# A change to a kernel

A Trainium2 kernel in raw Bass. Each change is traced through the code before it is run; then its result is given, and at the end why.

## The inputs

From the reference program:

~~~python
D_MODEL = 1024
BATCH = 1
SEQ = 256
DEPTH = 2
MEM_LEN = 256
CONV_DIM = 512
CONV_WIDTH = 3
MLA_HEADS = 8
QK_NOPE_DIM = 64
QK_ROPE_DIM = 32
V_HEAD_DIM = 64
Q_RANK = 384
KV_RANK = 256
ROPE_BASE = 10000.0
Q_BLOCK = 128
XATTN_HEADS = 4
XATTN_HEAD_DIM = D_MODEL // XATTN_HEADS
N_EXPERTS = 64
TOP_K = 8
N_GROUPS = 8
TOPK_GROUPS = 4
EXPERT_DIM = 256
SHARED_DIM = 256
ROUTE_SCALE = 2.5
LN_EPS = 1e-5
RMS_EPS = 1e-6
DEEPNORM_ALPHA = (2 * DEPTH) ** 0.25
DEEPNORM_BETA = (8 * DEPTH) ** -0.25
IN_SPLIT_SIZES = (CONV_DIM, CONV_DIM, CONV_DIM, Q_RANK, KV_RANK, QK_ROPE_DIM, D_MODEL, D_MODEL)
IN_DIM = 3 * CONV_DIM + Q_RANK + KV_RANK + QK_ROPE_DIM + 2 * D_MODEL
kernel_name = 'hybrid_conv_mla_memxattn_moe_deepnorm'
~~~

The reference program's inputs, by name, type and shape:

~~~text
x: float32 [1, 256, 1024]
mem: float32 [1, 256, 1024]
positions: int32 [1, 256]
w_in: float32 [2, 1024, 4256]
w_conv: float32 [2, 3, 1, 512]
w_conv_out: float32 [2, 512, 1024]
q_norm: float32 [2, 384]
w_uq: float32 [2, 384, 768]
kv_norm: float32 [2, 256]
w_uk: float32 [2, 256, 512]
w_uv: float32 [2, 256, 512]
w_attn_out: float32 [2, 512, 1024]
w_mix_out: float32 [2, 1024, 1024]
ln1_g: float32 [2, 1024]
ln1_b: float32 [2, 1024]
w_xq: float32 [2, 1024, 1024]
w_xk: float32 [2, 1024, 1024]
w_xv: float32 [2, 1024, 1024]
w_xo: float32 [2, 1024, 1024]
ln2_g: float32 [2, 1024]
ln2_b: float32 [2, 1024]
w_router: float32 [2, 1024, 64]
router_bias: float32 [2, 64]
w_gate: float32 [2, 64, 1024, 256]
w_up: float32 [2, 64, 1024, 256]
w_down: float32 [2, 64, 256, 1024]
ws_gate: float32 [2, 1024, 256]
ws_up: float32 [2, 1024, 256]
ws_down: float32 [2, 256, 1024]
ln3_g: float32 [2, 1024]
ln3_b: float32 [2, 1024]
~~~

## The kernel

This version passes the check below. Parts that the changes do not touch are left out, as marked.

~~~python
from contextlib import ExitStack
import numpy as np
import concourse.bass as bass
from concourse import mybir
ALU = mybir.AluOpType
ACT = mybir.ActivationFunctionType
AX_X = mybir.AxisListType.X
F32 = mybir.dt.float32
F32R = mybir.dt.float32r
I32 = mybir.dt.int32
P = 128
D_MODEL = 1024
SEQ = 256
DEPTH = 2
MEM_LEN = 256
CONV_DIM = 512
CONV_WIDTH = 3
HEADS = 8
NOPE = 64
ROPE = 32
HALF_ROPE = ROPE // 2
QK = NOPE + ROPE
V_DIM = 64
# ... lines 24 to 27 left out
X_DIM = D_MODEL // X_HEADS
EXPERTS = 64
TOP_K = 8
GROUPS = 8
TOP_GROUPS = 4
EXPERT_DIM = 256
# ... lines 34 to 36 left out
ALPHA = (2 * DEPTH) ** 0.25
MLA_SCALE = QK ** -0.5
X_SCALE = X_DIM ** -0.5
TT = SEQ // P
KC = D_MODEL // P
BANK = 512
SLOT = KC * BANK
RING = 6
UNITS = 8
# ... lines 46 to 59 stand in the diff
FAR = 1e4
TAKEN = 3e30
IN_B, IN_C, IN_H = 0, CONV_DIM, 2 * CONV_DIM
IN_Q = 3 * CONV_DIM
IN_KV = IN_Q + Q_RANK
# ... lines 65 to 72 left out
WORK = 4
# ... lines 74 to 78 left out
SETUP_USES = 1
BANK_USES = [len(range(b, n_jobs, WORK)) for b in range(WORK)]
def job(stage, i=0):
# ... lines 82 to 84 left out
LOADS = ["xk0", "cq", "ckv_uv", "c", "h", "b", "uq_uk", "ga0", "ga1", "gb0", "gb1", "conv_out", "attn_out",
         "mix0", "mix1", "xk1", "xq0", "xq1", "xv0", "xv1", "xo0", "xo1", "shared", "down_router"]
DENSE_USES = len(LOADS) // RING
# ... lines 88 to 97 left out
def build_trunk(nc, x, mem, positions, w_in, w_conv, w_conv_out, q_norm, w_uq, kv_norm, w_uk, w_uv,
                w_attn_out, w_mix_out, ln1_g, ln1_b, w_xq, w_xk, w_xv, w_xo, ln2_g, ln2_b,
                w_router, router_bias, w_gate, w_up, w_down, ws_gate, ws_up, ws_down, ln3_g, ln3_b, out):
    with ExitStack() as ctx:
        def sb(name, shape, dt=F32):
            return ctx.enter_context(nc.sbuf_tensor(name, shape, dt))
        def sem(name):
            return ctx.enter_context(nc.semaphore(name))
        ring = sb("ring", [P, RING, SLOT])
        memT = sb("memT", [P, KC, MEM_LEN])
# ... lines 108 to 112 left out
        earlier = sb("earlier", [P, P])
        ident_r = sb("ident_r", [P, P], F32R)
# ... lines 115 to 141 left out
        with (nc.sbuf_tensor("X", [P, TT, D_MODEL], F32) as X, nc.sbuf_tensor("XT", [P, KC, SEQ], F32) as XT,
              nc.sbuf_tensor("arena", [P, 20 * 1024], F32) as arena):
# ... lines 144 to 150 left out
        x_lo = sb("x_lo", [P, TT, D_MODEL], F32R)
        x_hi = sb("x_hi", [P, TT, D_MODEL], F32R)
        K = 1024
        KEYS = 2 * K
# ... lines 155 to 176 left out
        S = view(6 * K, HEADS, 3 * P)
# ... lines 178 to 185 left out
        xkT = arena[:, 0:KEYS].rearrange("p (c m) -> p c m", c=KC)
        xkT_own = view(2 * K, KC // 2, MEM_LEN)
        xV_ahead = arena[:, 0:K].rearrange("p (t d) -> p t d", t=TT)
# ... lines 189 to 218 left out
        unit = [ring[:, u, :] if u < RING else ahead[:, u - RING, :] for u in range(UNITS)] + [arena[:, 0:SLOT]]
# ... lines 220 to 226 left out
        work = [ctx.enter_context(nc.psum_tensor(f"work{b}", [P, BANK], F32)) for b in range(WORK)]
        moe_sum = [ctx.enter_context(nc.psum_tensor(f"moe_sum{b}", [P, BANK], F32)) for b in range(4)]
# ... lines 229 to 243 left out
        memory_filled = sem("memory_filled")
        memory_taken = sem("memory_taken")
        slot_loaded = [sem(f"slot_loaded{s}") for s in range(UNITS + 1)]
# ... lines 247 to 251 left out
        x_hi_ready = sem("x_hi_ready")
# ... lines 253 to 280 left out
        gated_ready = sem("gated_ready")
# ... lines 282 to 285 left out
        gather_filled = [sem("gather_filled_a"), sem("gather_filled_b")]
        gather_ready = [sem("gather_ready_a"), sem("gather_ready_b")]
# ... lines 288 to 293 left out
        def alone(eng, s, value):
            eng.wait_ge(s, value)
            eng.sem_inc(passed, 1)
        def ordered(eng, s):
            n, last = [0], [None]
            def step(ins):
                n[0] += 1
                last[0] = (s, n[0])
                return ins.then_inc(s, 1)
            def tell(ins, semaphore, value):
                last[0] = (semaphore, value)
                return ins.then_inc(semaphore, 1)
# ... lines 306 to 308 left out
            def settle():
                if last[0]:
                    eng.wait_ge(*last[0])
# ... lines 312 to 317 left out
        def wait_filled(eng, l, stage, i=0):
            b, n = job(stage, i)
            eng.wait_ge(filled[b], l * BANK_USES[b] + n)
            return work[b]
        def wait_taken(eng, l, stage, count=None, first=0):
            last = {}
            for i in range(first, JOBS[stage] if count is None else first + count):
                b, n = job(stage, i)
                last[b] = n
            for b, n in last.items():
                eng.wait_ge(taken[b], l * BANK_USES[b] + n)
        def in_halves(q, j):
            return q < 3 if j == 0 else q >= BATCH if j is None else False
        def gathers_on(j):
            return j is not None and j < LONG_BODIES - 1
        def in_ring(l, n):
# ... lines 334 to 342 stand in the diff
            if j is None:
                return m % UNITS, m // UNITS + 1
            n = order_of(l, j, m)
            return in_ring(l, n), uses_of(l, n)
        def units_used(u, l, base, body, j):
            if u == UNITS:
                return l * (LONG_ENDS[0] // LONG)
            n = body * RING_USES - l if j is None else base * RING_USES
            return n + (l + 1) * DENSE_USES if u < RING else n + DEPTH
        def snap(eng, value):
# ... lines 353 to 364 stand in the diff
            m2 = mem.rearrange("o s d -> (o s) d")
            sp.sem_inc(slot_loaded[0], 16)
            for t in range(TT):
                sp.dma_start(mem_sb[:, t, :], m2[t * P:(t + 1) * P, :]).then_inc(mem_loaded[t], 16)
            x2 = x.rearrange("o s d -> (o s) d")
            by_feature = {"cq": (IN_Q, Q_RANK), "c": (IN_C, BANK), "h": (IN_H, BANK), "b": (IN_B, BANK),
                          "ga0": (IN_GA, BANK), "ga1": (IN_GA + BANK, BANK),
                          "gb0": (IN_GB, BANK), "gb1": (IN_GB + BANK, BANK)}
            square = {"xk": w_xk, "xq": w_xq, "xv": w_xv}
            def layer_of(w, l):
                return w[bass.ds(l, 1)].rearrange("o k n -> (o k) n")
            def sources(name, l, s):
                if name in by_feature or name[:-1] in square:
                    if name in by_feature:
                        at, n = by_feature[name]
                        w = layer_of(w_in, l)
                    else:
                        n = BANK if l == 0 or name[:-1] == "xq" else BANK // 2
                        at = n * int(name[-1])
                        w = layer_of(square[name[:-1]], l)
                    v = w[:, at:at + n].rearrange("(p k) n -> p k n", k=KC)
                    dst = chunks(s, KC, n)
# ... lines 387 to 395 left out
                if name in ("conv_out", "attn_out"):
                    w = layer_of(w_conv_out if name == "conv_out" else w_attn_out, l)
                    v = w.rearrange("(k p) n -> p k n", p=P)
                    dst = chunks(s, 4, D_MODEL)
                    return [(dst[:, 0:2], v[:, 0:2]), (dst[:, 2:4], v[:, 2:4])]
                if name in ("mix0", "mix1", "xo0", "xo1"):
                    at = BANK * int(name[-1])
                    w = layer_of(w_mix_out if name[:3] == "mix" else w_xo, l)
                    v = w[:, at:at + BANK].rearrange("(k p) n -> p k n", p=P)
                    dst = chunks(s, KC, BANK)
# ... lines 406 to 420 left out
            def wait_read(l, n):
                if LOADS[n] == "down_router":
                    alone(sp, shared_down, l + 1)
                else:
                    b, k = job(*last_job[LOADS[n]])
                    alone(sp, filled[b], l * BANK_USES[b] + k)
            def load_ln(l, g, b, which):
                sp.wait_ge(ln_applied, l * 3 + which + 1)
                for j, w in ((0, g), (1, b)):
                    sp.dma_start(gb[:, j, :], w[bass.ds(l, 1)].rearrange("o d -> (o d)").partition_broadcast(P)
# ... lines 431 to 434 left out
            def wait_unit_read(m, pairs, halves):
                q, part = divmod(m - UNITS, 3)
                if part == 2:
                    alone(sp, down_filled[1], snap(sp, pairs + (q + 1)))
                else:
                    split = q >= 0 and in_halves(q, None)
# ... lines 441 to 453 stand in the diff
                    split = in_halves(q % BODY_PAIRS, q // BODY_PAIRS)
                    alone(sp, gate_up_done, snap(sp, (base + 1) * (2 * BODY_PAIRS) + (2 * q + (part if split else 1) + 1)))
            more, start = sp.alloc_register("sp_rounds"), sp.alloc_register("sp_start")
            base = 0
            for l in range(DEPTH):
                for n, name in enumerate(LOADS):
                    s = n % RING
                    if n < RING:
                        wait_unit_read(UNITS * RING_USES + s, base * BODY_PAIRS, base * (2 * BODY_PAIRS))
                    else:
                        wait_read(l, n - RING)
                    if name == "xq1":
                        load_ln(l, ln1_g, ln1_b, 0)
                    for i, (dst, src) in enumerate(sources(name, l, s)):
                        if l == 0 and n == 0 and i == 0:
                            sp.dma_start(dst, src).then_inc(first_half_loaded, 16)
                        else:
                            sp.dma_start(dst, src).then_inc(slot_loaded[s], 16)
                    if l == 0 and n == 0:
                        sp.dma_start(X[:, :, :], x2.rearrange("(t p) d -> p t d", p=P)).then_inc(x_loaded, 16)
                load_ln(l, ln2_g, ln2_b, 1)
                def load_unit(m, pair_first, j=None, experts=range(2)):
                    u, (q, part) = place_of(l, m, j)[0], divmod(m, 3)
                    for i in experts:
                        dst = unit[u][:, i * SLOT // 2:(i + 1) * SLOT // 2]
                        if part == 2:
                            dst = dst.rearrange("p (k n) -> p k n", k=2)
                            src = e_down[bass.ds(pair_first + i, 1)].rearrange("o p k d -> (o p) k d")
                        elif in_halves(q, j):
                            dst = dst.rearrange("p (e n) -> p e n", e=2)
                            src = (e_gate, e_up)[i][bass.ds(pair_first, 2), :, part * (KC // 2):(part + 1) * (KC // 2), :
                                                    ].rearrange("e p k f -> p e (k f)")
                        else:
                            dst = dst.rearrange("p (k n) -> p k n", k=KC)
                            src = (e_gate, e_up)[i][bass.ds(pair_first + part, 1)].rearrange("o p k f -> (o p) k f")
                        sp.dma_start(dst, src).then_inc(slot_loaded[u], 16)
                first = [l * EXPERTS + 2 * q for q in range(BODY_PAIRS)]
                for m in (0, 1):
                    wait_read(l, len(LOADS) - RING + m)
# ... lines 493 to 498 left out
                alone(sp, filled[b], l * BANK_USES[b] + n)
                load_unit(6, first[2], 0)
                if l > 0:
                    b, n = job("xoT", X_HEADS - 1)
                    alone(sp, filled[b], l * BANK_USES[b] + n)
                    load_unit(UNITS, first[UNITS // 3], 0, (0,))
                for m in (2, 3):
                    wait_read(l, len(LOADS) - RING + m)
                    load_unit(m, first[m // 3], 0)
                load_unit(7, first[2], 0)
                alone(sp, ln_applied, l * 3 + 3)
                load_unit(UNITS, first[UNITS // 3], 0, (1,))
                for m in (4, 5):
                    wait_read(l, len(LOADS) - RING + m)
                    load_unit(m, first[m // 3], 0)
# ... lines 514 to 523 stand in the diff
                    for half in range(2):
                        ks = slice(half * KC // 2, (half + 1) * KC // 2)
                        sp.dma_start(dst[:, ks], src[:, ks]).then_inc(slot_loaded[in_ring(l, n)], 16)
# ... lines 527 to 536 stand in the diff
                sp.reg_mov(start, LONG_BODIES)
                with sp.Fori(0, more) as r:
                    with sp.Fori(start, BODIES) as i:
                        load_body(sp.snap(base + r * BODIES + i), [sp.snap(n) for n in firsts(i)])
                    sp.reg_mov(start, 0)
                    alone(sp, routing_ready, l + 1)
                    sp.reg_load(more, rounds[0:1, bass.ds(l, 1)])
                alone(sp, down_filled[1], snap(sp, (base + LONG_BODIES + 1) * BODY_PAIRS))
                load_ln(l, ln3_g, ln3_b, 2)
                base = sp.value_load(bodies[0:1, l + 1:l + 2], min_val=BODIES * (l + 1), max_val=4 * BODIES * DEPTH)
            out_tiles = out.rearrange("o (t p) d -> p (o t) d", p=P)
            sp.wait_ge(layer_done, 1)
            sp.dma_start(out_tiles[:, 0, :], X[:, 0, :]).then_inc(out_stored, 16)
            for half in range(2):
                cols = slice(half * BANK, (half + 1) * BANK)
                sp.wait_ge(layer_done, half + 2)
                sp.dma_start(out_tiles[:, 1, cols], X[:, 1, cols]).then_inc(out_stored, 16)
            sp.wait_ge(out_stored, 48)
        @block.gpsimd
        def _(pool):
# ... lines 557 to 567 left out
            tell(pool.affine_select(out=ident[:, :], in_=ident[:, :], compare_op=ALU.not_equal, fill=1.0,
                                    base=0, pattern=[[-1, P]], channel_multiplier=1), ident_ready, 1)
            tell(pool.affine_select(out=earlier[:, :], in_=earlier[:, :], compare_op=ALU.is_ge, fill=1.0,
                                    base=0, pattern=[[-1, P]], channel_multiplier=1), consts_ready, 2)
# ... lines 572 to 578 left out
            def inverse_root(dst, src, ready):
                pool.tensor_tensor(dst, src, minus_half[:, :], ALU.pow).then_inc(ready, 1)
            for l in range(DEPTH):
# ... lines 582 to 591 left out
                for c in (0, 2):
                    m = mask[:, c * P:(c + 1) * P]
                    ins = pool.affine_select(out=m, in_=m, compare_op=ALU.is_ge, fill=MASKED,
                                             base=0, pattern=[[-1, P]], channel_multiplier=1)
                    if c == 0:
                        step(ins)
                    else:
                        ins.then_inc(mask_ready, 1)
# ... lines 600 to 602 left out
                def apply_norm(which, t):
# ... lines 604 to 606 left out
                    step(pool.tensor_tensor(X[:, t, :], XN[:, t, :], gb[:, 0, :], ALU.mult))
                    settle()
                    ins = pool.tensor_tensor(X[:, t, :], X[:, t, :], gb[:, 1, :], ALU.add)
                    if t == TT - 1:
                        ins.then_inc(ln_applied, 1)
                    elif which == 1:
                        ins.then_inc(first_applied, 1)
                    else:
                        step(ins)
                for which in range(2):
                    for t in range(TT):
                        root(which, t)
# ... lines 619 to 625 stand in the diff
                if l < DEPTH - 1:
                    for t in range(TT):
                        apply_norm(2, t)
                restart()
        @block.tensor
        def _(pe):
            seen = {}
            def wait_stages(l, *stages):
                last = {}
                for stage in stages:
                    for i in range(JOBS[stage]):
                        b, n = job(stage, i)
                        last[b] = max(n, last.get(b, 0))
                for b, n in last.items():
# ... lines 640 to 648 left out
            def close_job(mm, stage, i=0):
                mm.then_inc(filled[job(stage, i)[0]], 1)
            def wait_load(uses, name):
                n = LOADS.index(name)
                pe.wait_ge(slot_loaded[n % RING], snap(pe, (uses + (n // RING + 1)) * 32))
                return n % RING
            def accumulate(dst, pairs, arrived=None):
                for k, (a, b) in enumerate(pairs):
                    if arrived:
                        arrived(k)
                    mm = pe.matmul(dst, a, b, start=(k == 0), stop=(k == len(pairs) - 1))
                return mm
            def wait_job(l, stage, i):
                bank, n = job(stage, i)
                if n > seen.get(bank, -1):
                    pe.wait_ge(taken[bank], l * BANK_USES[bank] + n)
# ... lines 665 to 675 left out
            pe.sem_inc(gate_up_done, 2 * BODY_PAIRS)
            pe.sem_inc(down_filled[1], BODY_PAIRS)
            for u in range(RING, UNITS):
                pe.sem_inc(slot_loaded[u], 32 * DEPTH)
# ... lines 680 to 713 left out
            def by_feature(l, stage, i, src, weights, at=0, arrived=None, count=2):
                w = open_job(l, stage, i)
                k = weights.shape[1]
                for m in range(count):
                    cols = slice(at + m * P, at + (m + 1) * P)
# ... lines 719 to 727 left out
            for l in range(DEPTH):
                base = done
# ... lines 730 to 848 left out
                if l > 0:
                    pe.wait_ge(memory_taken, 2 * AHEAD_UNITS * l)
# ... lines 851 to 861 left out
                def transpose_probs(h):
                    pe.wait_ge(xprobs_ready, l * X_HEADS + (h + 1))
                    w = open_job(l, "xpT", h)
                    for m in range(2):
                        for t in range(TT):
                            at = t * MEM_LEN + m * P
# ... lines 868 to 901 left out
                def share(t, w, part):
                    weights = chunks(slot, KC, EXPERT_DIM, (part // 2) * SLOT // 2)
                    cols = slice((part % 2) * P, (part % 2 + 1) * P)
# ... lines 905 to 933 left out
                    for c in range(2):
                        mm = add_shared(t, half, c)
                mm.then_inc(shared_down, 1)
                def gather(c, bank):
                    dst = work[bank][:, :].rearrange("p (k t s) -> p k t s", t=TT, s=SLOTS)
# ... lines 939 to 945 stand in the diff
                    for k in range(BATCH):
                        mm = pe.transpose(work[bank][:, k * P:(k + 1) * P],
                                          sel_gate[:, k, :, :, :].rearrange("p e t s -> p (e t s)"), ident[:, :])
                    mm.then_inc(gated_filled, 1)
                for b in range(WORK):
                    last = SETUP_USES + max(n for n in range(n_jobs) if n % WORK == b) // WORK + 1
                    if last > seen.get(b, -1):
                        pe.wait_ge(taken[b], l * BANK_USES[b] + last)
                        seen[b] = last
                pe.wait_ge(ident_r_ready, 1)
                pe.wait_ge(x_split_ready, l * TT + TT)
# ... lines 957 to 977 stand in the diff
                        for q, half in order:
                            rows = slice(q * SLOTS, (q + 1) * SLOTS)
                            mm = pe.matmul(moe_sum[2 * (q % TT) + half][:, :], selT[rows, b, k, :],
                                           part[rows, half * BANK:(half + 1) * BANK],
                                           start=False, stop=False, skip_group_check=True)
                    return mm
                def scatter_straight(b, k, pairs):
                    for half in range(2):
                        pe.wait_ge(hi_ready[half], pairs)
                        pe.wait_ge(lo_ready[half], pairs)
                    scatter(b, k, ((0, 0), (1, 0), (2, 1), (3, 1))).then_inc(straight_done, 1)
# ... lines 989 to 995 stand in the diff
                    selections = snap(pe, body * 2 + l)
                    if j is None:
                        pe.wait_ge(gather_ready[0], snap(pe, batch * (KC // 2)))
                        pe.wait_ge(gated_ready, batch)
                        def finish_last():
                            scatter_straight(1, BATCH - 1, pairs)
                            scatter_crossed(1, BATCH - 1, pairs)
                        gather_first(batch, finish_last)
                    for q in range(BODY_PAIRS):
# ... lines 1005 to 1007 left out
                        def wait_unit(m):
                            u, n = place_of(l, m, j)
                            pe.wait_ge(slot_loaded[u], loaded[(u >= RING) + (u >= UNITS)] + 32 * n)
                            return unit[u]
                        halves = in_halves(q, j)
                        arrived = [wait_unit(3 * q + i) for i in range(1 if halves else 2)]
                        for c in range(KC):
                            if halves and c == KC // 2:
                                arrived.append(wait_unit(3 * q + 1))
                            if k == 0:
                                pe.wait_ge(gather_ready[c % 2], (batch + b) * (KC // 2) + (c // 2 + 1))
                            for e in range(2):
# ... lines 1020 to 1024 left out
                                rows = slice(e * TT * SLOTS, (e + 1) * TT * SLOTS)
                                mm = pe.matmul(work[0][rows, :],
                                               gathered_pair(b, c, k)[:, rows],
# ... lines 1028 to 1030 left out
                        if scatters:
                            if k == 1:
                                pe.wait_ge(selT_ready, batch + (b + 1))
                            scatter_straight((b - (k == 0)) % 2, (k - 1) % BATCH, pairs + q)
                        if early:
                            if k == 0:
                                pe.wait_ge(sel_ready, selections + (b + 2))
                            pe.wait_ge(gather_ready[0], (batch + (b + 1)) * (KC // 2) + k)
                            if k == 3:
# ... lines 1040 to 1045 stand in the diff
                        mm.then_inc(hidT_filled, 1)
                        if scatters:
                            scatter_crossed((b - (k == 0)) % 2, (k - 1) % BATCH, pairs + q)
                        pe.wait_ge(hidT_ready, pairs + (q + 1))
                        wd_unit = wait_unit(3 * q + 2)
                        for half in range(2):
                            w = work[1 + half]
                            if half == 1 and early:
                                pe.wait_ge(gather_ready[1], (batch + (b + 1)) * (KC // 2) + (k + 1))
                            for c in range(2):
                                for e in range(2):
                                    rows = slice(e * TT * SLOTS, (e + 1) * TT * SLOTS)
                                    wd = wd_unit.rearrange("p (e k n) -> p e k n", e=2, k=2)
                                    mm = pe.matmul(w[rows, :], hidT[:, c, rows], wd[:, e, c, half * BANK:(half + 1) * BANK],
                                                   start=(c == 0), stop=(c == 1))
                            mm.then_inc(down_filled[half], 1)
                        if k == 2 and early:
                            pe.wait_ge(sel_gate_ready, selections + (b + 2))
                            pe.wait_ge(gather_ready[0], (batch + (b + 1)) * (KC // 2) + (k + 1))
# ... lines 1065 to 1097 stand in the diff
                with pe.Fori(0, more) as r:
                    with pe.Fori(start, BODIES) as i:
                        expert_body(pe.snap(base + r * BODIES + i))
                    pe.reg_mov(start, 0)
                    alone(pe, routing_ready, l + 1)
                    pe.reg_load(more, rounds[0:1, bass.ds(l, 1)])
                done = pe.value_load(bodies[0:1, l + 1:l + 2], min_val=BODIES * (l + 1), max_val=4 * BODIES * DEPTH)
                scatter_straight(1, BATCH - 1, done * BODY_PAIRS)
                scatter_crossed(1, BATCH - 1, done * BODY_PAIRS)
        @block.scalar
        def _(act):
# ... lines 1109 to 1124 left out
            def norm_transposed(l, stage, which):
                for i in (0, 2):
                    w = wait_filled(act, l, stage, i)
                    for c in range(2):
                        k = PAR_LN + 2 * which * KC + 2 * i + c
                        ins = act.activation(XT[:, 2 * i + c, :], w[:, c * SEQ:(c + 1) * SEQ], ACT.Identity,
# ... lines 1131 to 1134 left out
            def tile_transposed(l, stage, which, t):
                w = wait_filled(act, l, stage, 2 * t)
                for c in range(KC // 2):
                    k = PAR_LN + 2 * which * KC + c
                    ins = act.activation(XT[:, c, t * P:(t + 1) * P], w[:, c * P:(c + 1) * P], ACT.Identity,
# ... lines 1140 to 1154 left out
            def take_xk(l, half):
                for i in range(2):
# ... lines 1157 to 1160 left out
                    at = 4 * half + 2 * i
# ... lines 1162 to 1165 left out
            for l in range(DEPTH):
                base = done
# ... lines 1168 to 1201 left out
                def exps(g):
                    act.wait_ge(max_ready, l * 2 + (g + 1))
                    for h in range(4 * g, 4 * g + 4):
                        for t, cols in ((0, slice(0, P)), (1, slice(P, 3 * P))):
                            ins = act.activation(S[:, h, cols], S[:, h, cols], ACT.Exp, scale=MLA_SCALE,
                                                 bias=row_max[:, h, t:t + 1], accum_out=row_sum[:, h, t:t + 1])
                    ins.then_inc(exp_ready, 1)
# ... lines 1209 to 1230 left out
                for h in range(X_HEADS):
                    act.wait_ge(xmax_ready, l * X_HEADS + (h + 1))
                    w = wait_filled(act, l, "xscores", h)
                    for t in range(TT):
                        cols = slice(t * MEM_LEN, (t + 1) * MEM_LEN)
                        ins = act.activation(xS[:, h, cols], w[:, cols], ACT.Exp, scale=X_SCALE,
                                             bias=row_max[:, h, t:t + 1], accum_out=row_sum[:, h, t:t + 1])
                    take(ins, l, "xscores", h)
                for i in range(4):
                    w = wait_filled(act, l, "xv", i)
                    n = BANK if l == 0 else BANK // 2
                    take(act.copy(xV[:, i % 2, (i // 2) * n:(i // 2 + 1) * n], w[:, 0:n]), l, "xv", i)
                for h in range(0, X_HEADS, 2):
                    w = wait_filled(act, l, "xpT", h)
                    take(act.copy(xpT[:, h, :, :], w[:, :].rearrange("p (m t) -> p m t", m=2)), l, "xpT", h)
# ... lines 1246 to 1252 stand in the diff
                act.wait_ge(first_applied, l + 1)
                round_input(0)
                tile_transposed(l, "xT2", 1, 1)
                w = wait_filled(act, l, "router")
                take(act.activation(score, w[:, 0:TT * P].rearrange("p (t e) -> p t e", t=TT)[:, :, 0:EXPERTS], ACT.Sigmoid),
# ... lines 1258 to 1265 left out
                def take_gather(b, c, bank, count):
                    act.wait_ge(gather_filled[c % 2], count)
                    act.copy(gathered(b, c), work[bank][:, :].rearrange("p (k n) -> p k n", k=BATCH)
                             ).then_inc(gather_ready[c % 2], 1)
                def take_gated(bank, count):
                    act.wait_ge(gated_filled, count)
# ... lines 1272 to 1282 stand in the diff
                    batch = snap(act, body * 2)
                    if j is None:
                        gather_first(batch)
                    for q in range(BODY_PAIRS):
                        b, k = q // BATCH, q % BATCH
                        early = b == 0 or gathers_on(j)
                        act.wait_ge(gate_up_done, halves + 2 * (BODY_PAIRS + q + 1))
                        if k == 3 and early:
                            act.wait_ge(selT_ready, batch + (b + 2))
                            act.wait_ge(slot_gate_ready, batch + (b + 2))
                        act.activation(hid, work[0][:, 0:EXPERT_DIM], ACT.Silu).then_inc(silu_ready, 1)
# ... lines 1294 to 1299 stand in the diff
                                     ).then_inc(hi_ready[half], 1)
                        if k == 2 and early:
                            take_gated(3, batch + (b + 2))
# ... lines 1303 to 1318 stand in the diff
                with act.Fori(0, more) as r:
                    with act.Fori(start, BODIES) as i:
                        expert_body(act.snap(base + r * BODIES + i), None)
                    act.reg_mov(start, 0)
                    alone(act, routing_ready, l + 1)
                    act.reg_load(more, rounds[0:1, bass.ds(l, 1)])
                done = act.value_load(bodies[0:1, l + 1:l + 2], min_val=BODIES * (l + 1), max_val=4 * BODIES * DEPTH)
                normalize(l, 2, range(TT) if l < DEPTH - 1 else (1,))
                restart()
        @block.vector
        def _(dve):
            step, tell, take, settle, restart = ordered(dve, dve_order)
            def then(ins):
                step(ins)
# ... lines 1333 to 1338 left out
            dve.tensor_copy(ident_r[:, :], ident[:, :]).then_inc(ident_r_ready, 1)
# ... lines 1340 to 1342 left out
            for t in range(TT):
                for half in range(2):
                    cols = slice(half * BANK, (half + 1) * BANK)
                    dve.tensor_copy(XN[:, t, cols], X[:, t, cols]).then_inc(norm_ready[half], 1)
# ... lines 1347 to 1369 left out
            def add_and_normalize(l, stage, which, between=None):
# ... lines 1371 to 1376 left out
                for t in range(TT):
                    for half in range(2):
                        if between and t == 1 and half == 1:
                            between()
                        cols = slice(half * BANK, (half + 1) * BANK)
# ... lines 1382 to 1408 left out
                for half in range(2):
                    cols = slice(half * BANK, (half + 1) * BANK)
# ... lines 1411 to 1418 left out
                for half in range(2):
                    cols = slice(half * BANK, (half + 1) * BANK)
# ... lines 1421 to 1448 left out
            for l in range(DEPTH):
# ... lines 1450 to 1604 left out
                def share(t):
                    dve.wait_ge(shared_act_ready, l * TT + (t + 1))
                    w = wait_filled(dve, l, "shared", t)
                    cols = slice(t * P, (t + 1) * P)
# ... lines 1609 to 1613 left out
                for t in range(TT):
# ... lines 1615 to 1617 left out
                    rows = slice(t * GROUPS, (t + 1) * GROUPS)
# ... lines 1619 to 1664 left out
                def take_gated(b, count):
                    dve.wait_ge(gated_ready, count)
                    dve.tensor_scalar(selT[:, b, :, :], gated, 0.0, None, ALU.is_gt).then_inc(selT_ready, 1)
                    dve.tensor_reduce(slot_gate[:, b, :], gated, AX_X, ALU.add).then_inc(slot_gate_ready, 1)
                def take_gather(b, c, bank, count):
                    dve.wait_ge(gather_filled[1], count)
                    dve.tensor_copy(gathered(b, c), work[bank][:, :].rearrange("p (k n) -> p k n", k=BATCH)
                                    ).then_inc(gather_ready[1], 1)
                settle()
                build_sel(slice(0, 2 * BATCH))
# ... lines 1675 to 1681 stand in the diff
                then(dve.tensor_scalar(busiest[:, 1:2], busiest[:, 0:1], float(SLOTS), 1.0, ALU.is_gt, ALU.add))
                for n in range(2, P // SLOTS):
                    then(dve.tensor_scalar(busiest[:, 2:3], busiest[:, 0:1], float(n * SLOTS), None, ALU.is_gt))
                    then(dve.tensor_tensor(busiest[:, 1:2], busiest[:, 1:2], busiest[:, 2:3], ALU.add))
                step(dve.tensor_copy(rounds[:, l:l + 1], busiest[0:1, 1:2]))
# ... lines 1687 to 1691 left out
                def expert_body(body, i, j):
                    pairs = snap(dve, body * BODY_PAIRS)
                    batch = snap(dve, body * 2)
# ... lines 1695 to 1700 left out
                    for q in range(BODY_PAIRS):
                        b, k = q // BATCH, q % BATCH
                        early = b == 0 or gathers_on(j)
                        if k == 0:
                            dve.wait_ge(gather_filled[1], (batch + (b + 1)) * (KC // 2))
                            build_sel(upcoming[b])
                            dve.wait_ge(slot_gate_ready, batch + (b + 1))
                        dve.wait_ge(silu_ready, pairs + (q + 1))
# ... lines 1709 to 1711 left out
                        dve.wait_ge(hidT_filled, pairs + (q + 1))
# ... lines 1713 to 1716 left out
                        for half in range(2):
                            cols = slice(half * BANK, (half + 1) * BANK)
                            dve.wait_ge(hi_ready[half], pairs + (q + 1))
# ... lines 1720 to 1728 left out
                with dve.Fori(0, more) as r:
# ... lines 1730 to 1732 left out
                    dve.wait_ge(sel_gate_ready, (base + (r + 1) * BODIES) * 2 + (l + 1))
# ... lines 1734 to 1738 left out
                dve.wait_ge(scattered, done * BODY_PAIRS)
# ... lines 1740 to 1744 left out
def kernel(**inputs):
# ... lines 1746 to 1751 left out
    for name in _INS:
        a = _np.ascontiguousarray(inputs[name])
        arrays[f"in_{name}"] = a
        args.append(nc.dram_tensor(f"in_{name}", a.shape, _mybir.dt.from_np(a.dtype), kind="ExternalInput").ap())
    args.append(nc.dram_tensor("out_0", inputs["x"].shape, _mybir.dt.float32, kind="ExternalOutput").ap())
# ... lines 1757 to 1759 left out
~~~

## The check

Each version is built for the chip and then run in the instruction-level simulator with its race detector on. The run must end, and the outputs must be finite and agree with the reference within bounds. A version can fail by a data race, a semaphore race, a deadlock, NaN or inf, wrong values, a read of memory that it has not written, or a refusal by the build. The simulator fills memory that was never written with NaN and refuses most reads of bytes that still belong to an earlier tile.

## Change 1, to the kernel above

~~~diff
--- before.py
+++ after.py
@@ -46,14 +46,16 @@
 LONG = UNITS + 1
 LONG_BODIES = 3
 LONG_ENDS = (26, 72)
-AHEAD_AT = 2
-AHEAD_UNITS = 2
+AHEAD_BODY = LONG_BODIES - 1
+AHEAD_ORDER = (62, 69)
+AHEAD_UNITS = len(AHEAD_ORDER)
 SLOTS = 32
 PAIRS = EXPERTS // 2
 BATCH = 4
 BODY_PAIRS = 2 * BATCH
 BODIES = PAIRS // BODY_PAIRS
-FIRST_BANKS = (3, 1, 2)
+FIRST_BANKS = (3, 0, 2, 3, 0, 2, 3, 1)
+GATE_BANK = 1
 RING_USES = 3 * BODY_PAIRS // UNITS
 PADDED = EXPERTS + 2 * BATCH
 MASKED = -1e30
@@ -334,9 +336,12 @@
             return n % LONG if n < LONG_ENDS[l] else (n - LONG_ENDS[l]) % UNITS
         def order_of(l, j, m):
             n = j * 3 * BODY_PAIRS + m
-            return n + AHEAD_UNITS if l < DEPTH - 1 and j >= AHEAD_AT else n
-        def ahead_order(i):
-            return AHEAD_AT * 3 * BODY_PAIRS + i
+            if l < DEPTH - 1:
+                for at in AHEAD_ORDER:
+                    n += n >= at
+            return n
+        def unit_at(l, n):
+            return n - sum(at < n for at in AHEAD_ORDER) if l < DEPTH - 1 else n
         def uses_of(l, n):
             return sum(in_ring(l, i) == in_ring(l, n) for i in range(n + 1))
         def place_of(l, m, j):
@@ -353,12 +358,6 @@
             return value if isinstance(value, int) else eng.snap(value)
         def chunks(slot, k, n, at=0):
             return ring[:, slot, at:at + k * n].rearrange("p (k n) -> p k n", k=k)
-        def in_chunks(x, t):
-            return x[:, t, :].rearrange("p (q c) -> p c q", c=KC)
-        def in_rows(x, t):
-            return x[:, t, :].rearrange("p (c q) -> p q c", c=KC)
-        def by_chunk(x, t):
-            return x[:, t, :].rearrange("p (c q) -> p c q", c=KC)
         block = ctx.enter_context(nc.Block())
         @block.sync
         def _(sp):
@@ -441,13 +440,10 @@
                     alone(sp, gate_up_done, snap(sp, halves + (2 * q + (part if split else 1) + 1)))
             def wait_place_read(l, n, base):
                 last = max(i for i in range(n) if in_ring(l, i) == in_ring(l, n))
-                for i in range(AHEAD_UNITS):
-                    if l < DEPTH - 1 and last == ahead_order(i):
-                        alone(sp, memory_filled, 2 * i + 2)
-                        return
-                if l < DEPTH - 1 and last > ahead_order(0):
-                    last -= AHEAD_UNITS
-                q, part = divmod(last, 3)
+                if l < DEPTH - 1 and last in AHEAD_ORDER:
+                    alone(sp, memory_filled, 2 * AHEAD_ORDER.index(last) + 2)
+                    return
+                q, part = divmod(unit_at(l, last), 3)
                 if part == 2:
                     alone(sp, down_filled[1], snap(sp, (base + 1) * BODY_PAIRS + (q + 1)))
                 else:
@@ -514,10 +510,15 @@
                 def load_body(body, pair_firsts):
                     pairs, halves = snap(sp, (body + 1) * BODY_PAIRS), snap(sp, (body + 1) * (2 * BODY_PAIRS))
                     for m in range(UNITS * RING_USES):
-                        wait_unit_read(m, pairs, halves)
+                        n = LONG_BODIES * 3 * BODY_PAIRS + (AHEAD_UNITS if l < DEPTH - 1 else 0) + m - UNITS
+                        held = l < DEPTH - 1 and n in AHEAD_ORDER
+                        if held:
+                            alone(sp, memory_filled, 2 * AHEAD_UNITS)
+                        last = m if held else max(m, UNITS + unit_at(l, n) - LONG_BODIES * 3 * BODY_PAIRS)
+                        wait_unit_read(last if m < UNITS else m, pairs, halves)
                         load_unit(m, pair_firsts[m // 3])
                 def load_ahead(i, w):
-                    n = ahead_order(i)
+                    n = AHEAD_ORDER[i]
                     wait_place_read(l, n, base)
                     dst = unit[in_ring(l, n)].rearrange("p (k n) -> p k n", k=KC)
                     src = layer_of(w, l + 1)[:, BANK:2 * BANK].rearrange("(p k) n -> p k n", k=KC)
@@ -527,10 +528,10 @@
                 def firsts(i):
                     return [l * EXPERTS + i * (2 * BODY_PAIRS) + 2 * q for q in range(BODY_PAIRS)]
                 for j in range(LONG_BODIES):
-                    if j == AHEAD_AT and l < DEPTH - 1:
-                        load_ahead(0, w_xk)
-                        load_ahead(1, w_xv)
                     for m in range(0 if j else LONG, UNITS * RING_USES):
+                        if l < DEPTH - 1 and order_of(l, j, m) - 1 in AHEAD_ORDER:
+                            i = AHEAD_ORDER.index(order_of(l, j, m) - 1)
+                            load_ahead(i, (w_xk, w_xv)[i])
                         wait_place_read(l, order_of(l, j, m), base)
                         load_unit(m, firsts(j)[m // 3], j)
                 sp.reg_mov(more, 1)
@@ -619,7 +620,7 @@
                         apply_norm(which, t)
                 for t in range(TT):
                     pool.wait_ge(x_hi_ready, l * TT + (t + 1))
-                    pool.tensor_tensor(by_chunk(x_lo, t), in_chunks(X, t), by_chunk(x_hi, t).bitcast(F32),
+                    pool.tensor_tensor(x_lo[:, t, :], X[:, t, :], x_hi[:, t, :].bitcast(F32),
                                        ALU.subtract).then_inc(x_split_ready, 1)
                 for t in range(TT):
                     root(2, t)
@@ -939,7 +940,7 @@
                     for t in range(TT):
                         src = sel[:, :, :, t, :].rearrange("p k e s -> p (k e) s")
                         for part in (x_hi, x_lo):
-                            mm = pe.matmul(dst[:, :, t, :], part[:, t, c * P:(c + 1) * P], src,
+                            mm = pe.matmul(dst[:, :, t, :], part[:, t, c::KC], src,
                                            start=(part is x_hi), stop=(part is x_lo))
                     mm.then_inc(gather_filled[c % 2], 1)
                 def transpose_gated(bank):
@@ -957,21 +958,23 @@
                 def gather_first(batch, between=None):
                     pe.wait_ge(sel_ready, snap(pe, batch + (l + 1)))
                     for c in range(KC):
-                        if c >= 3:
+                        if FIRST_BANKS[c] == GATE_BANK:
+                            pe.wait_ge(gated_ready, snap(pe, batch + 1))
+                        elif c >= 3:
                             pe.wait_ge(gather_ready[(c - 3) % 2], snap(pe, batch * (KC // 2) + ((c - 3) // 2 + 1)))
-                        gather(c, FIRST_BANKS[c % 3])
-                        if c == 0 and between:
+                        gather(c, FIRST_BANKS[c])
+                        if c == 1 and between:
                             between()
                         if c == 1:
                             pe.wait_ge(sel_gate_ready, snap(pe, batch + (l + 1)))
-                            transpose_gated(0)
-                    pe.wait_ge(gated_ready, snap(pe, batch + 1))
+                            transpose_gated(GATE_BANK)
+                    last = max(c for c in range(KC) if FIRST_BANKS[c] == 0)
+                    pe.wait_ge(gather_ready[last % 2], snap(pe, batch * (KC // 2) + (last // 2 + 1)))
                 gather_first(snap(pe, base * 2))
                 def add_input(i):
                     t, half = i // 2, i % 2
                     for part in (x_hi, x_lo):
-                        rows = in_rows(part, t)[:, half * (BANK // KC):(half + 1) * (BANK // KC), :]
-                        pe.matmul(moe_sum[i][:, :].rearrange("p (q c) -> p q c", c=KC), ident_r[:, :], rows,
+                        pe.matmul(moe_sum[i][:, :], ident_r[:, :], part[:, t, half * BANK:(half + 1) * BANK],
                                   start=False, stop=False, skip_group_check=True)
                 def scatter(b, k, order):
                     for part in (out_hi, out_lo):
@@ -989,7 +992,27 @@
                 def scatter_crossed(b, k, pairs):
                     pe.wait_ge(straight_done, pairs)
                     scatter(b, k, ((2, 0), (3, 0), (0, 1), (1, 1))).then_inc(scattered, 1)
+                def memory_ahead(job):
+                    i, part = job // 2, job % 2
+                    u, n = in_ring(l, AHEAD_ORDER[i]), uses_of(l, AHEAD_ORDER[i])
+                    pe.wait_ge(slot_loaded[u], ((DENSE_USES if u < RING else DEPTH) + n) * 32)
+                    weights = unit[u].rearrange("p (k n) -> p k n", k=KC)
+                    if job:
+                        pe.wait_ge(memory_taken, job)
+                    else:
+                        pe.wait_ge(gather_ready[0], ((AHEAD_BODY + 1) * 2) * (KC // 2))
+                    if i == 0:
+                        for m in range(2):
+                            cols = slice((2 * part + m) * P, (2 * part + m + 1) * P)
+                            mm = accumulate(work[3][:, m * SEQ:(m + 1) * SEQ],
+                                            [(weights[:, c, cols], memT[:, c, :]) for c in range(KC)])
+                    else:
+                        mm = accumulate(work[3][:, :], [(memT[:, c, part * P:(part + 1) * P], weights[:, c, :])
+                                                        for c in range(KC)])
+                    mm.then_inc(memory_filled, 1)
                 def expert_body(body, j=None):
+                    if j is None and l < DEPTH - 1:
+                        pe.wait_ge(memory_taken, 2 * AHEAD_UNITS)
                     loaded = [snap(pe, units_used(u, l, base, body, j) * 32) for u in (0, RING, UNITS)]
                     pairs = snap(pe, body * BODY_PAIRS)
                     batch = snap(pe, body * 2)
@@ -1040,6 +1063,8 @@
                                 pe.wait_ge(gated_ready, batch + (b + 2))
                             gather(2 * k, 3)
                             gather(2 * k + 1, 2)
+                        if l < DEPTH - 1 and j == AHEAD_BODY and b == 1:
+                            memory_ahead(k)
                         pe.wait_ge(hid_ready, pairs + (q + 1))
                         for c in range(2):
                             mm = pe.transpose(work[0][:, c * P:(c + 1) * P], hid[:, c::2], ident[:, :])
@@ -1065,33 +1090,7 @@
                             transpose_gated(3)
                         if j == 0 and q >= BODY_PAIRS - 4:
                             add_input(q - (BODY_PAIRS - 4))
-                def memory_ahead():
-                    weights = []
-                    for i in range(AHEAD_UNITS):
-                        u, n = in_ring(l, ahead_order(i)), uses_of(l, ahead_order(i))
-                        credit = DENSE_USES if u < RING else DEPTH
-                        pe.wait_ge(slot_loaded[u], (credit + n) * 32)
-                        weights.append(unit[u].rearrange("p (k n) -> p k n", k=KC))
-                        for part in range(2):
-                            bank = (0, 3)[part]
-                            if i == 0 and bank == 3:
-                                pe.wait_ge(gather_ready[0], (base + AHEAD_AT) * 2 * (KC // 2) + KC // 2)
-                            if i == 1:
-                                pe.wait_ge(memory_taken, part + 1)
-                            if i == 0:
-                                for m in range(2):
-                                    cols = slice((2 * part + m) * P, (2 * part + m + 1) * P)
-                                    mm = accumulate(work[bank][:, m * SEQ:(m + 1) * SEQ],
-                                                    [(weights[0][:, c, cols], memT[:, c, :]) for c in range(KC)])
-                            else:
-                                mm = accumulate(work[bank][:, :],
-                                                [(memT[:, c, part * P:(part + 1) * P], weights[1][:, c, :])
-                                                 for c in range(KC)])
-                            mm.then_inc(memory_filled, 1)
-                    pe.wait_ge(memory_taken, 2 * AHEAD_UNITS)
                 for j in range(LONG_BODIES):
-                    if j == AHEAD_AT and l < DEPTH - 1:
-                        memory_ahead()
                     expert_body(snap(pe, base + j), j)
                 pe.reg_mov(more, 1)
                 pe.reg_mov(start, LONG_BODIES)
@@ -1246,7 +1245,7 @@
                     w = wait_filled(act, l, "xoT", h)
                     take(act.copy(xoT[:, 2 * h:2 * h + 2, :], w[:, :].rearrange("p (m t) -> p m t", m=2)), l, "xoT", h)
                 def round_input(t):
-                    act.copy(by_chunk(x_hi, t), in_chunks(X, t)).then_inc(x_hi_ready, 1)
+                    act.copy(x_hi[:, t, :], X[:, t, :]).then_inc(x_hi_ready, 1)
                 normalize(l, 1, (0,))
                 tile_transposed(l, "xT2", 1, 0)
                 normalize(l, 1, (1,))
@@ -1272,11 +1271,19 @@
                     act.copy(gated, work[bank][:, :].rearrange("p (k t) -> p k t", k=BATCH)).then_inc(gated_ready, 1)
                 def gather_first(batch):
                     for c in range(0, KC, 2):
-                        take_gather(0, c, FIRST_BANKS[c % 3], snap(act, batch * (KC // 2) + (c // 2 + 1)))
+                        take_gather(0, c, FIRST_BANKS[c], snap(act, batch * (KC // 2) + (c // 2 + 1)))
                         if c == 0:
-                            take_gated(0, snap(act, batch + 1))
+                            take_gated(GATE_BANK, snap(act, batch + 1))
                     act.wait_ge(selT_ready, snap(act, batch + 1))
                     act.wait_ge(slot_gate_ready, snap(act, batch + 1))
+                def take_memory(i):
+                    act.wait_ge(memory_filled, i + 1)
+                    if i < 2:
+                        ins = act.copy(xkT[:, KC // 2 + 2 * i:KC // 2 + 2 * i + 2, :],
+                                       work[3][:, :].rearrange("p (m t) -> p m t", m=2))
+                    else:
+                        ins = act.copy(xV_ahead[:, i - 2, :], work[3][:, :])
+                    ins.then_inc(memory_taken, 1)
                 def expert_body(body, j):
                     pairs = snap(act, body * BODY_PAIRS)
                     halves = snap(act, body * (2 * BODY_PAIRS))
@@ -1294,6 +1301,8 @@
                         if early:
                             for i in range(2):
                                 take_gather(1 - b, 2 * k + i, 3 - i, (batch + (b + 1)) * (KC // 2) + (k + 1))
+                        if l < DEPTH - 1 and j == AHEAD_BODY and b == 1:
+                            take_memory(k)
                         for half in range(2):
                             act.wait_ge(down_filled[half], pairs + (q + 1 + BODY_PAIRS * half))
                             act.copy(out_hi[:, half * BANK:(half + 1) * BANK], work[1 + half][:, :]
@@ -1303,16 +1312,6 @@
                 gather_first(snap(act, base * 2))
                 with act.Fori(0, LONG_BODIES - 1) as i:
                     expert_body(act.snap(base + i), 0)
-                if l < DEPTH - 1:
-                    for i in range(2 * AHEAD_UNITS):
-                        act.wait_ge(memory_filled, i + 1)
-                        w = work[(0, 3)[i % 2]][:, :]
-                        if i < 2:
-                            ins = act.copy(xkT[:, KC // 2 + 2 * i:KC // 2 + 2 * i + 2, :],
-                                           w.rearrange("p (m t) -> p m t", m=2))
-                        else:
-                            ins = act.copy(xV_ahead[:, i - 2, :], w)
-                        ins.then_inc(memory_taken, 1)
                 expert_body(snap(act, base + (LONG_BODIES - 1)), LONG_BODIES - 1)
                 act.reg_mov(more, 1)
                 act.reg_mov(start, LONG_BODIES)
@@ -1675,7 +1674,7 @@
                 build_gated(slice(0, 2 * BATCH), snap(dve, base * 2 + (l + 1)))
                 def gather_first(batch):
                     for c in range(1, KC, 2):
-                        take_gather(0, c, FIRST_BANKS[c % 3], snap(dve, batch * (KC // 2) + (c // 2 + 1)))
+                        take_gather(0, c, FIRST_BANKS[c], snap(dve, batch * (KC // 2) + (c // 2 + 1)))
                         if c == 1:
                             take_gated(0, snap(dve, batch + 1))
                 gather_first(snap(dve, base * 2))
~~~

### Trace

1. The hunks in diff order.
 - Constants: `AHEAD_ORDER = (62, 69)` replaces orders 48 and 49. `FIRST_BANKS` becomes an eight-entry bank table and `GATE_BANK = 1`.
 - `order_of` and `unit_at`: the map between unit numbers and load orders, for l = 0 only.
 - Helpers `in_chunks`, `in_rows`, `by_chunk` go.
 - SP: `wait_place_read`, `load_body`, `load_ahead` and the long-body loop.
 - Pool, ACT, PE: `x_lo` and `x_hi` are plain instead of chunk-permuted; `gather` reads `c::KC`; `add_input` reads contiguous columns.
 - PE `gather_first`: banks 3,0,2,3,0,2,3,1, the gate on bank 1, `between` after c = 1.
 - PE `memory_ahead(job)` moves into `expert_body`, on `work[3]`; ACT gets `take_memory`; the old blocks go.
 - DVE `gather_first`: new bank table.

2. The order map. At l = 0 raw unit n = 24j+m. Raw 61 stays 61, raw 62 becomes 63, raw 67 becomes 68, raw 68 becomes 69 and then 70, raw 71 becomes 73. `unit_at` inverts: 63 to 62, 68 to 67, 70 to 68, 73 to 71. So 62 and 69 are the only holes, and `order_of(l, j, m) - 1 in AHEAD_ORDER` fires exactly at 63 and 70. The total is 74 orders: 26 in the ring of nine give units 0–7 three uses each, and the other 48 give six more. That is 9 = 3 bodies × RING_USES, agreeing with `units_used` for body 3.

3. Slots of the holes. `in_ring(0, 62)` = 36 % 8 = 4; `in_ring(0, 69)` = 43 % 8 = 3. Uses of unit 4 are 4,13,22,30,38,46,54,62, the eighth; PE waits (4+8)·32. Unit 3 has nine uses up to 69; PE waits (4+9)·32. `load_ahead` does two DMAs of 16, hence 32 per use. The counts agree.

4. Can SP overwrite a unit early? Load 62 waits for order 54, raw 54, q = 18 part 0, on `gate_up_done`. Load 69 waits for order 61 likewise. Load 70 has `last` = 62 and waits `memory_filled` ≥ 2, reached by job 1, the last reader of unit 4. Load 71 has `last` = 63, raw 62, a down unit, and takes `down_filled[1]`. All are covered.

5. `load_body` after the long bodies, l = 0: n = 66+m. For m = 0, `unit_at(66)` = 65 and last = max(0, 1) = 1, so divmod(-7,3) = (-3,2): the down of body 2's q = 5, which is raw 65. m = 1 gives 2 and m = 2 gives 3, raws 66 and 67, both gate/up units of q = 6. m = 3 is n = 69, held: `memory_filled` ≥ 4, which job 3 gives. m = 4..7 give n = 70..73 and last = m. Does the shifted wait hold for a later body, where the predecessor is m−8? It waits for a PE event later than the needed one, and MATMULs complete in program order by the Trainium skill's TensorE page. Held m = 3 also keeps its own `wait_unit_read(3)`. At l = 1, n = 64+m gives last = m, as before.

6. Does SP or PE wait in a circle? PE at body 2, q = 4 uses orders 60 and 61, then job 0 (order 62), then down order 63. q = 5 uses 64, 65, job 1, then 66. q = 6 uses 67, 68, job 2 (69), then 70. Load 70 needs job 1, one pair earlier. Body 3's m = 3 needs job 3, whose pair ends at order 73, loaded before it. Load order and consumption order coincide, so no cycle appears.

7. PE and ACT around `work[3]`. For j = 2, `gathers_on` is false, so with b = 1 `early` is false: no gather and no `transpose_gated(3)` touches bank 3. Job 0 waits `gather_ready[0]` ≥ 3·2·4 = 24. Batches 0–5 give four each, so 24 is c = 6 of batch 5, the last ACT read of bank 3; the gate read was closed at k = 3 by `pe.wait_ge(gated_ready, batch + (b + 2))`. Jobs 1–3 wait `memory_taken` ≥ job. ACT takes job k after its SiLU and before `down_filled`, while PE issues job k before `hid_ready`; the SiLU needs only `gate_up_done`. The removed final wait reappears as `pe.wait_ge(memory_taken, 2 * AHEAD_UNITS)` ahead of body 3's bank 3 gather.

8. ACT's loop gives j = 0 for bodies 0 and 1 and j = 2 for the static call, so `take_memory` runs four times, i = 0..3. The writes are `xkT[:, 4+2i:...]`, arena 1024–2047, and `xV_ahead`, arena 0–1023. Do they meet unit 8, arena 0–4095? At l = 0 unit 8 holds only orders 8 and 17, read in body 0, long before PE's increment of `memory_filled` that ACT waits for. In job 0 the groups m = 0 and m = 1 share a bank, but one completes before the other's start flag clears bits, and the first group's data stays.

9. `gather_first` on PE. c = 0 uses bank 3, c = 1 bank 0. In a looped body, is bank 0 free before `between`? Its last contents are the hidT transposes, and PE has passed `hidT_ready` for that pair. Then `finish_last` waits `hi_ready` and `lo_ready` of both halves, freeing banks 1 and 2 before the gate in 1 and c = 2 in 2. c = 3 (bank 3) waits c = 0; c = 4 (bank 0) waits c = 1; c = 5 (bank 2) waits c = 2; c = 6 (bank 3) waits c = 3. c = 7 (bank 1) waits `gated_ready`, the bank's last reader. At the end last = 4 and `gather_ready[0]` ≥ +3 frees bank 0 for gate/up. Bank 1's c = 7 read precedes the down matmul through the k = 0 waits on `gather_ready[c % 2]`.

10. The readers agree: ACT takes 0,2,4,6 from 3,2,0,3 and the gate from 1; DVE takes 1,3,5,7 from 0,3,2,1. DVE's `take_gated(0, ...)` names a batch, not a bank. ACT's order c0, gate, c2 follows PE's order c0, c1, gate, c2, so no circular wait forms. On the first call of a layer, every bank's `taken` wait precedes it.

11. The split. Formerly x_hi[c·128+q] = X[8q+c]; now `part[:, t, c::KC]` picks X[c+8q], 128 columns, the same operand. `add_input` formerly put X back into (q c) order; the contiguous slice is that order. The `x_hi` output stays F32R, Pool subtracts through the F32 bitcast, and the strided stationary steps 8 elements in the free dimension, with dim 0 still the partitions. Element alignment holds.

12. Names: `job` as a parameter hides the helper only inside `memory_ahead`, which does not call it. Whether left-out lines use a removed helper is not visible.

13. No fault survived. The riskiest access is body 3's reload of unit 3 over the held memory weights, closed by `alone(sp, memory_filled, 2 * AHEAD_UNITS)`; next is bank 1's reuse at c = 7, closed by the `gated_ready` wait. The forecast is that the version passes.

Verdict before the run: it passes the check (chance of passing: 90 in 100).

### Result

The version passed the check. It also gave the right result on a Trainium2 chip.

## Why change 1 passed

A near version failed with a data race:

~~~text
PsumBankConflict: PSUM bank conflict (core 0): PE WRITE(work0) and the earlier Activation READ(work0) both use PSUM bank 0, partitions 0-31, and nothing orders them: the earlier instruction is Activation instruction #113 and engine PE is only synchronized with Activation instructions through #112.
Prior Instruction I-8720 : ACT TensorCopy wait:S[gather_filled_a]>=3 out=[dt.float32@arena_set+6144:[[20480, 128], [1, 512]]] in=[dt.float32@work0_set:[[512, 128], [1, 512]]]  update:S[gather_ready_a]++1
[cut]
~~~

From that version to this one:

~~~diff
--- before.py
+++ after.py
@@ -969,4 +969,6 @@
                             pe.wait_ge(sel_gate_ready, snap(pe, batch + (l + 1)))
                             transpose_gated(GATE_BANK)
+                    last = max(c for c in range(KC) if FIRST_BANKS[c] == 0)
+                    pe.wait_ge(gather_ready[last % 2], snap(pe, batch * (KC // 2) + (last // 2 + 1)))
                 gather_first(snap(pe, base * 2))
                 def add_input(i):
~~~

The place most easily broken is PSUM bank 0 after `gather_first`. The new `FIRST_BANKS` puts chunk 4 there; earlier the gate used bank 0 and the closing `gated_ready` wait covered it. The gate now sits in `GATE_BANK` 1, and that wait moved ahead of chunk 7.

Inside the loop PE waits for chunk 2 before chunk 5, for chunk 3 before chunk 6, and for `gated_ready` before chunk 7. None covers Activation's copy of chunk 4. The next PE write, `pe.matmul(work[0][rows, :]`, first asks `gather_ready[0]` only for chunk 0.

The line that keeps it right is `pe.wait_ge(gather_ready[last % 2], ...)` with `last` = 4, so `gather_ready[0]` must reach batch·4 + 3. Without it the near version failed: Activation read `work0` behind `gather_filled_a` ≥ 3, the count for chunk 4, and PE was ordered only through #112, likely the chunk 2 copy. The message names #113 as the reader; the PE write is likely the first gate/up matmul.

The rule is in the message and in the Trainium skill's PSUM page: two engines on one bank and quadrant must be ordered. The near version on a chip was not run.

The trace in hindsight. The forecast was right. Step 9 decided it: it walked the eight entries of the bank table and closed bank 0 with "last = 4 and `gather_ready[0]` ≥ +3", the very wait the near version lacks. Step 13 ranked unit 3's reload as riskiest; no run here removes that wait, so the ranking is untested. Step 12 left open whether left-out lines use a removed helper; the successful build and run settle that.

To carry over. When a rotation of PSUM banks is retabled and a consumer's bank moves, list each bank's last reader and check that the next writer waits on that reader, since a wait that covered the old bank may no longer cover the new one.
